# A change to a kernel

A Trainium2 kernel in Tile. Each change is traced through the code before it is run; then its result is given, and at the end why.

## The inputs

From the reference program:

~~~python
D_MODEL = 1024
BATCH = 1
SEQ = 1024
DEPTH = 1
DEC_BATCH = 8
DEC_SEQ = 4
PAST_LEN = 2048
PAGE_SIZE = 128
HEAD_DIM = 64
MIX_WIDTH = D_MODEL
ATT_WIDTH = MIX_WIDTH // 2
CONV_DIM = MIX_WIDTH - ATT_WIDTH
N_Q_HEADS = ATT_WIDTH // HEAD_DIM
N_KV_HEADS = 2
GQA_GROUP = N_Q_HEADS // N_KV_HEADS
CONV_GROUPS = CONV_DIM // HEAD_DIM
CONV_WIDTH = 3
WINDOW = 128
BLOCK = 128
N_BUCKETS = 32
MAX_DISTANCE = 128
D_FF = 2816
D_PLE = 256
RMS_EPS = 1e-6
IN_COLS = ATT_WIDTH + 2 * N_KV_HEADS * HEAD_DIM + 3 * CONV_DIM
NEG_INF = -1e30
kernel_name = "hybrid_swa_shortconv_macaron_decoder_step"
_drawn_inputs = setup_inputs
def setup_inputs(seed: int = 0) -> dict:
    key = jax.random.key(seed)
    ks = jax.random.split(key, 32)
    f32 = jnp.float32
    def nrm(k, shape, scale):
        return jax.random.normal(k, shape, f32) * scale
    def gain(k, shape):
        return 1.0 + 0.05 * jax.random.normal(k, shape, f32)
    win = min(WINDOW, PAST_LEN)
    D = D_MODEL
    return {
        "x_prompt": nrm(ks[0], (BATCH, SEQ, D), 1.0),
        "x_sample": nrm(ks[1], (DEC_BATCH, DEC_SEQ, D), 1.0),
        "p_prompt": nrm(ks[2], (DEPTH, BATCH, SEQ, D_PLE), 1.0),
        "p_sample": nrm(ks[3], (DEPTH, DEC_BATCH, DEC_SEQ, D_PLE), 1.0),
        "cache_k": nrm(ks[4], (DEPTH, DEC_BATCH, win, N_KV_HEADS, HEAD_DIM), 1.0),
        "cache_v": nrm(ks[5], (DEPTH, DEC_BATCH, win, N_KV_HEADS, HEAD_DIM), 1.0),
        "state_conv": nrm(ks[6], (DEPTH, DEC_BATCH, CONV_WIDTH - 1, CONV_DIM), 1.0),
        "rel_bias": nrm(ks[7], (N_BUCKETS, N_Q_HEADS), 0.5),
        "g_ffn1": gain(ks[8], (DEPTH, D)),
        "w1_gate": nrm(ks[9], (DEPTH, D, D_FF), D ** -0.5),
        "w1_up": nrm(ks[10], (DEPTH, D, D_FF), D ** -0.5),
        "w1_down": nrm(ks[11], (DEPTH, D_FF, D), D_FF ** -0.5),
        "g_mix": gain(ks[12], (DEPTH, D)),
        "w_in": nrm(ks[13], (DEPTH, D, IN_COLS), D ** -0.5),
        "q_norm": gain(ks[14], (DEPTH, HEAD_DIM)),
        "k_norm": gain(ks[15], (DEPTH, HEAD_DIM)),
        "sinks": nrm(ks[16], (DEPTH, N_Q_HEADS), 1.0),
        "w_conv": nrm(ks[17], (DEPTH, CONV_WIDTH, CONV_DIM), CONV_WIDTH ** -0.5),
        "w_out": nrm(ks[18], (DEPTH, MIX_WIDTH, D), MIX_WIDTH ** -0.5),
        "g_ffn2": gain(ks[19], (DEPTH, D)),
        "w2_gate": nrm(ks[20], (DEPTH, D, D_FF), D ** -0.5),
        "w2_up": nrm(ks[21], (DEPTH, D, D_FF), D ** -0.5),
        "w2_down": nrm(ks[22], (DEPTH, D_FF, D), D_FF ** -0.5),
        "g_ple": gain(ks[23], (DEPTH, D)),
        "w_ple_gate": nrm(ks[24], (DEPTH, D, D), D ** -0.5),
        "w_ple_proj": nrm(ks[25], (DEPTH, D_PLE, D), D_PLE ** -0.5),
    }
def setup_inputs(seed=0):
    import zlib
    import numpy as np
    out = dict(_drawn_inputs(seed))
    spreads = {}
    factors = {'q_norm': 8.0, 'sinks': 8.0, 'g_ffn2': 3.669, 'g_ple': 7.761}
    for name, (base, spread) in spreads.items():
        noise = np.random.default_rng([zlib.crc32(name.encode()), seed]).standard_normal(out[name].shape)
        drawn = base * np.exp(spread * noise) if base else spread * noise
        out[name] = __import__('jax').numpy.asarray(drawn.astype(out[name].dtype))
    for name, factor in factors.items():
        out[name] = (out[name] * factor).astype(out[name].dtype)
    return out
~~~

## The kernel

This version passes the check below. Parts that the changes do not touch are left out, as marked.

~~~python
from contextlib import ExitStack
import concourse.bass as bass
import concourse.tile as tile
from concourse import mybir
from concourse._compat import with_exitstack
F32 = mybir.dt.float32
F32R = mybir.dt.float32r
I32 = mybir.dt.int32
AF = mybir.ActivationFunctionType
ALU = mybir.AluOpType
AX = mybir.AxisListType
P = 128
D = 1024
KT = 8
SEQ = 1024
NS = 32
NT = 1056
NB = 8
FF = 22
EPS = 1e-6
NEG = -1e30
CS = [0, 384, 768]
CW = [384, 384, 288]
CT = [3, 3, 3]
# ... lines 25 to 31 stand in the diff
WC = 32
GQ, GK = 44, 45
SK, SKS = 46, 54
BD = 56
BO = 64
NVEC = 66
HALF = [slice(0, 64), slice(64, 128)]
ARENA = 49152
OPAT = [
    {1: 8448, 2: 10560, 3: 12672, 5: 14784, 6: 16896, 7: 19008, 4: 21120, 0: 35776},
    {1: 23232, 2: 25344, 3: 27456, 0: 29568, 4: 29568, 7: 35776},
]
# ... lines 44 to 57 stand in the diff
URAW = [42560, 43584]
URAW2 = [6144, 7168]
MIXAT = [0, 3072, 42560]
SLOT = [21504 + 1056 * i for i in range(9)] + [46720, 47776]
WOUT2 = [21504 + 2048 * i for i in range(4)]
@with_exitstack
def tile_decoder_layer(
    ctx, tc, xT, peT, vecs, ident_d, table, onehot, w1gu, w1d, win, wout, w2gu, w2d, wpp, wpg,
    kcT, vc, stT, yT, kwpT, vwp, cvp, kwsT, vws, cvs,
):
# ... lines 68 to 71 left out
    small = ctx.enter_context(tc.tile_pool(name="small", bufs=2))
    dram = ctx.enter_context(tc.tile_pool(name="dram", bufs=1, space=bass.MemoryType.DRAM))
# ... lines 74 to 77 left out
    def at(name, o, n, dt=F32, rows=P):
        assert o + n <= ARENA
        key = (name, o, n)
        if key not in placed:
            placed[key] = nc.alloc_sbuf_tensor_at(f"{name}_a{o}", [P, n], dt, offset=base + 4 * o).ap()
        return placed[key][:rows]
    xr = at("x", 0, KT * NT).rearrange("p (k t) -> p k t", k=KT)
    X = [xr[:, k] for k in range(KT)]
# ... lines 86 to 93 left out
    def psb(pool=None):
        return (pool or mm).tile([P, 512], F32, name="ps", tag="ps")
    now = [0]
# ... lines 97 to 106 left out
        while flag not in flags:
# ... lines 108 to 110 left out
    st = {"dma": 0, "split": 0, "done": 0, "end": 0}
# ... lines 112 to 120 left out
    def split_one():
        i = st["split"]
        pump_dma()
        raw = raws.pop(i)
        hi = at("whi", unit_at(i), 1024, F32R)
        lo = at("wlo", unit_at(i) + 1024, 1024, F32R)
        nc.scalar.copy(out=hi, in_=raw)
# ... lines 128 to 136 left out
        while i not in parts:
# ... lines 138 to 140 left out
    def wdone(i):
        assert i == st["done"], (i, st)
        parts.pop(i)
        st["done"] += 1
    def tick(split=True):
        now[0] += 1
        if split and can_split():
            split_one()
        while queue and min(queue)[0] <= now[0]:
            run_first()
    def drain():
        while queue:
            run_first()
    UNIT = {}
    def add_units(name, ap, n):
        UNIT[name] = len(units)
        for i in range(n):
            units.append(ap[i])
    add_units("win", win, 18)
    add_units("wout", wout, 8)
    add_units("wpg", wpg, 8)
# ... lines 162 to 168 stand in the diff
    ones = const.tile([P, 1], F32, name="ones")
    nc.vector.memset(ones, 1.0)
    nc.scalar.dma_start(out=vec, in_=vecs)
    nc.scalar.dma_start(out=ident, in_=ident_d)
    warm = wtile("warm", shape=[P, P])
    nc.vector.memset(warm, 0.0)
    wps = psb(sm)
    for _ in range(12):
        nc.tensor.matmul(wps[:, :P], lhsT=warm, rhs=warm, start=True, stop=True)
    xnh, xnl = [None] * 3, [None] * 3
    accs = [None] * 3
    rbs = {}
    def rsqrt_chain(*parts):
# ... lines 182 to 186 left out
        for _ in range(3):
# ... lines 188 to 194 left out
        rsqrt_chain((ms, y, small.tile([P, n], F32, name="nt", tag=f"nt{n}", bufs=1 if n > 6 else 2)))
    def tiles_of(c):
        return [(i, i * P, min(P, CW[c] - i * P)) for i in range(CT[c])]
    def cols(c):
# ... lines 199 to 205 stand in the diff
            sq = wtile("sq")
            nc.scalar.activation(out=sq[:, :W], in_=X[k][:, cols(c)], func=AF.Square)
            nc.gpsimd.tensor_tensor(out=accs[c], in0=accs[c], in1=sq[:, :W], op=ALU.add)
    def xn_tiles(c):
        W = CW[c]
# ... lines 211 to 217 stand in the diff
        nc.vector.scalar_tensor_tensor(out=xnl[c][k], in0=X[k][:, cols(c)], scalar=gc, in1=xnh[c][k].bitcast(F32), op0=ALU.mult, op1=ALU.subtract)
    def rb_of(name, s):
        if name not in rbs:
            rbs[name] = slot(s, [P, NT], F32, "rb")
        return rbs[name]
    def norm_r(c, name, s, d=2):
        W = CW[c]
        def stat():
            p2 = psb(sm)
            ms = small.tile([P, 3], F32, name="pms", tag="pms")
            r = small.tile([P, 3], F32, name="pr", tag="pr")
            nc.vector.memset(ms, 1.0)
            for i, o, n in tiles_of(c):
                nc.tensor.matmul(p2[:n, i:i + 1], lhsT=accs[c][:, o:o + n], rhs=ones, start=True, stop=True)
            nf = 3 if c < 2 else 2
            nc.vector.tensor_scalar(out=ms[:, :nf], in0=p2[:, :nf], scalar1=1.0 / D, scalar2=EPS, op0=ALU.mult, op1=ALU.add)
            if nf < 3:
                nc.vector.tensor_scalar(out=ms[:NS, 2:3], in0=p2[:NS, 2:3], scalar1=1.0 / D, scalar2=EPS, op0=ALU.mult, op1=ALU.add)
            small_chain(ms, r, 3)
            p3 = psb(sm)
            for i, o, n in tiles_of(c):
                nc.tensor.matmul(p3[:, o:o + n], lhsT=r[:n, i:i + 1].broadcast_to([n, P]), rhs=ident[:n, :n], start=True, stop=True)
            nc.scalar.copy(out=rb_of(name, s)[:, cols(c)], in_=p3[:, :W])
            flags.add((name, c))
        after(d, stat)
# ... lines 243 to 259 stand in the diff
    def split(hi, lo, src, neg=False):
        if neg:
            nc.scalar.activation(out=hi, in_=src, func=AF.Identity, scale=-1.0)
            nc.vector.scalar_tensor_tensor(out=lo, in0=src, scalar=-1.0, in1=hi.bitcast(F32), op0=ALU.mult, op1=ALU.subtract)
        else:
            nc.scalar.copy(out=hi, in_=src)
            nc.vector.tensor_tensor(out=lo, in0=src, in1=hi.bitcast(F32), op=ALU.subtract)
    wn_ = [0]
    def wload(gu, j):
        r = []
        for i in range(4):
            t = at("wr", WRAW + 512 * (wn_[0] % 6), 512)
            wn_[0] += 1
            nc.sync.dma_start(out=t, in_=gu[j, i])
            r.append(t)
        return r
    def whl(base):
        return at("wh", base, 512, F32R), at("wl", base + 512, 512, F32R)
    class Weights:
        def __init__(self, gu, j):
            r = wload(gu, j)
            s = [at("ws", WS + 512 * i, 512) for i in range(4)]
            add = nc.gpsimd.tensor_tensor
            add(out=s[0], in0=r[2], in1=r[3], op=ALU.add)
            add(out=s[1], in0=s[0], in1=r[0], op=ALU.add)
            add(out=s[2], in0=r[0], in1=r[2], op=ALU.add)
            add(out=s[3], in0=s[1], in1=r[1], op=ALU.add)
            self.of = {1: r[0], 2: r[1], 3: s[3], 4: r[3], 5: s[0], 6: s[1], 7: s[2]}
            self.w = {}
        def split(self, o):
            self.w[o] = whl(WAT[o])
            split(self.w[o][0], self.w[o][1], self.of[o])
        def __getitem__(self, o):
            return self.w[o]
    def lead_weights(gu, j):
        r = wload(gu, j)
        places = [WAT[6], WAT[7], WAT[3], WS] if j % 2 else [WAT[1], WAT[2], WAT[5], WAT[4]]
        w = []
        for i in range(4):
            w.append(whl(places[i]))
            nc.scalar.copy(out=w[i][0], in_=r[i])
            nc.vector.tensor_tensor(out=w[i][1], in0=r[i], in1=w[i][0].bitcast(F32), op=ALU.subtract)
# ... lines 302 to 309 stand in the diff
    def op_pair(c, o, part, kp):
        return op_t(c, o, part, kp).rearrange("p (k t) -> p k t", k=2)
    def op_k(c, o, part, k):
        return op_t(c, o, part, k // 2)[:, HH * (k % 2):HH * (k % 2 + 1)]
# ... lines 314 to 319 stand in the diff
                ks = slice(k * P, (k + 1) * P)
                last = k == 3
                bh, bl = op_k(self.ch, o, 0, k), op_k(self.ch, o, 1, k)
                nc.tensor.matmul(ps[:, :HH], lhsT=wh[:, ks], rhs=bh, start=(start and k == 0), stop=False, skip_group_check=True)
                nc.tensor.matmul(ps[:, :HH], lhsT=wl[:, ks], rhs=bh, start=False, stop=False, skip_group_check=True)
                nc.tensor.matmul(ps[:, :HH], lhsT=wh[:, ks], rhs=bl, start=False, stop=last, skip_group_check=True)
        def step(self, o):
            if o == 1:
                self.b = psb()
            elif o == 5:
                self.c = psb()
            elif o == 2:
                self.a = psb()
            ps = self.b if o in (1, 6, 7, 4) else self.c if o in (5, 3) else self.a
            self.product(o, ps, o in (1, 5, 2))
# ... lines 335 to 340 stand in the diff
                of.step(o)
    gn = [0]
    def g_tile():
# ... lines 344 to 359 stand in the diff
            nc.scalar.activation(out=th, in_=g, func=AF.Tanh, scale=0.5)
            nc.vector.scalar_tensor_tensor(out=g, in0=th, scalar=1.0, in1=g, op0=ALU.add, op1=ALU.mult)
        def out1(self):
            nc.scalar.copy(out=self.g[:, 0], in_=self.b[:, :HH])
        def out5(self):
            pass
        def out2(self):
            nc.vector.tensor_tensor(out=self.g[:, 0], in0=self.a[:, :HH], in1=self.g[:, 0], op=ALU.add)
            self.silu(0)
        def out6(self):
            nc.scalar.copy(out=self.g[:, 1], in_=self.b[:, :HH])
        def out7(self):
            self.u = wtile("u", shape=[P, HH])
            nc.vector.tensor_copy(out=self.u, in_=self.c[:, :HH])
            nc.vector.scalar_tensor_tensor(out=self.u, in0=self.b[:, :HH], scalar=-1.0, in1=self.u, op0=ALU.mult, op1=ALU.subtract)
        def out3(self):
            nc.vector.tensor_tensor(out=self.g[:, 1], in0=self.c[:, :HH], in1=self.g[:, 1], op=ALU.add)
            self.silu(1)
# ... lines 378 to 384 stand in the diff
            blocks = [(w[2 * row], (1, 0)[h]), (w[2 * row + 1], (2, 3)[h])]
            for bi, ((wh, wl), o) in enumerate(blocks):
                for k in range(4):
                    ks = slice(k * P, (k + 1) * P)
                    bh, bl = op_k(c, o, 0, k), op_k(c, o, 1, k)
                    first, last = bi == 0 and k == 0, bi == 1 and k == 3
                    nc.tensor.matmul(ps[:, :HH], lhsT=wh[:, ks], rhs=bh, start=first, stop=False)
                    nc.tensor.matmul(ps[:, :HH], lhsT=wl[:, ks], rhs=bh, start=False, stop=False)
                    nc.tensor.matmul(ps[:, :HH], lhsT=wh[:, ks], rhs=bl, start=False, stop=last)
            return ps
        for h in range(2):
            ps = halfmm(0, h)
            th = th_tile()
            nc.scalar.activation(out=th, in_=ps[:, :HH], func=AF.Tanh, scale=0.5)
            nc.vector.scalar_tensor_tensor(out=g[:, h], in0=th, scalar=1.0, in1=ps[:, :HH], op0=ALU.add, op1=ALU.mult)
            yield
        for h in range(2):
            ps = halfmm(1, h)
            nc.vector.tensor_tensor(out=g[:, h], in0=ps[:, :HH], in1=g[:, h], op=ALU.mult)
# ... lines 404 to 422 left out
    def n_stat(c):
# ... lines 424 to 428 left out
        rows = [(0, P), (P, P), (2 * P, HH - 2 * P)]
# ... lines 430 to 448 left out
    def split_op(c, o, kp, src, neg=False):
        split(op_pair(c, o, 0, kp), op_pair(c, o, 1, kp), src, neg)
    def n_y(c, kp, g, j):
# ... lines 452 to 456 left out
        for h in range(2):
            split_op(c, ((1, 0), (2, 3))[j][h], kp, block(c, 2 * kp + 4 * j, h))
    tmp3 = lambda name: wtile(name, shape=[P, 2, HH])
    def n_t5(c, kp):
        t = tmp3("nt1")
        nc.gpsimd.tensor_tensor(out=t, in0=block(c, 2 * kp, 0), in1=block(c, 2 * kp, 1), op=ALU.subtract)
        split_op(c, 5, kp, t)
    tcell = {}
    def n_t7(c, kp):
        t = tcell[c, kp] = tmp3("nt3")
        nc.gpsimd.tensor_tensor(out=t, in0=block(c, 2 * kp, 1), in1=block(c, 2 * kp + 4, 1), op=ALU.subtract)
        split_op(c, 7, kp, t, True)
    def n_t6(c, kp):
        t = tmp3("nt2")
        nc.gpsimd.tensor_tensor(out=t, in0=tcell[c, kp], in1=block(c, 2 * kp, 0), op=ALU.subtract)
        split_op(c, 6, kp, t)
        tcell[c, kp] = t
    def n_t4(c, kp):
        t = tmp3("nt4")
        nc.gpsimd.tensor_tensor(out=t, in0=tcell[c, kp], in1=block(c, 2 * kp + 4, 0), op=ALU.add)
# ... lines 477 to 483 stand in the diff
            for _ in lead_group(lead[j], j, c, g_tile()):
                for _ in range(per):
                    if bg:
                        bg.pop(0)()
                now[0] += 1
        n1 = len(bg)
        lead[1] = lead_weights(gu, 1)
        run(0, 0, -(-n1 // 8))
        run(1, 0, -(-n1 // 8))
        while bg:
            bg.pop(0)()
        for kp in range(2):
            for f in (n_t5, n_t7, n_t6, n_t4):
                bg.append(lambda f=f, kp=kp: f(0, kp))
        for kp in range(2):
            bg.append(lambda kp=kp: n_t5(1, kp))
        run(0, 1)
        lead[2] = lead_weights(gu, 2)
        run(1, 1)
        run(2, 0)
        while bg:
            bg.pop(0)()
        run(2, 1)
        w = Weights(gu, LEAD)
        for o in OPS:
            w.split(o)
        for kp in range(2):
            for f in (n_t7, n_t6, n_t4):
                f(1, kp)
        prev = None
# ... lines 514 to 616 stand in the diff
    def bias_table():
        tb = const.tile([33, 8], F32, name="tb")
        oh = wtile("oh", shape=[33, TBL])
        nc.gpsimd.dma_start(out=tb, in_=table)
        nc.gpsimd.dma_start(out=oh, in_=onehot)
        ps = psb(sm)
        nc.tensor.matmul(ps[:8, :TBL], lhsT=tb, rhs=oh, start=True, stop=True)
        t = wtile("tbv", shape=[8, TBL])
        nc.vector.tensor_copy(out=t, in_=ps[:8, :TBL])
        nc.gpsimd.dma_start(out=tb_d, in_=t)
        flat = tb_d.rearrange("h m -> (h m)")
        nc.gpsimd.dma_start(out=rep_d, in_=flat.unsqueeze(0).broadcast_to([P, PITCH]))
    pv = peT.rearrange("p (k t) -> p k t", k=2)
    PL = 14784
    praw = [at("praw", PL + 1056 * k, 1056) for k in range(2)]
    ph = [at("peh", PL + 2112 + 1056 * k, 1056, F32R) for k in range(2)]
    pl = [at("pel", PL + 4224 + 1056 * k, 1056, F32R) for k in range(2)]
    qraw = [at("wppr", PL + 6336 + 1024 * k, 1024) for k in range(2)]
    qh = [at("wpph", PL + 8384 + 1024 * k, 1024, F32R) for k in range(2)]
    ql = [at("wppl", PL + 10432 + 1024 * k, 1024, F32R) for k in range(2)]
# ... lines 637 to 673 left out
    steps0 = chunk0_steps(G1)
    for k in range(KT):
        n_square(0, k)
    steps0.pop(0)()
# ... lines 678 to 680 left out
    while steps0:
        steps0.pop(0)()
    lw1 = lead_weights(w1gu, 0)
    for k in range(KT):
        nc.sync.dma_start(out=chunk(k, 1), in_=xin[:, k, HC:NT])
# ... lines 686 to 688 left out
    for m in range(4, 8):
        for c in range(2):
            pe_group(m, c)
    for k in range(KT):
# ... lines 693 to 720 stand in the diff
    ks = [slot(0, [P, 1056], F32R, "ks0"), slot(10, [P, 1056], F32R, "ks1")]
    kend = at("kend", 31520, 160)
    vtm = slot(1, [P, 8, P], F32, "vtm")
    vsm = at("vsm", 44864, P, rows=NS)
# ... lines 725 to 727 left out
    misc = at("misc", 31008, 512)
# ... lines 729 to 731 left out
    sst = at("sst", 14592, 64).rearrange("p (i b s) -> p i b s", i=4, b=8)
    rep_f = rep_d.rearrange("q m -> (q m)")
    rows = rep_f[127:127 + 127 * (PITCH - 1)].rearrange("(q r) -> q r", r=PITCH - 1)
    lastrow = rep_f[127 + 127 * (PITCH - 1):]
    for h in range(8):
        o = h * TBL
        nc.gpsimd.dma_start(out=bias[h // 4][:127, h % 4], in_=rows[:, o:o + 256])
# ... lines 739 to 751 left out
        W = CW[c]
        kg = wtile("kg")
        sq = wtile("ksq")
        nc.vector.tensor_tensor(out=kg[:, :W], in0=ps[:, :W], in1=rbc("nm", c), op=ALU.mult)
# ... lines 756 to 787 left out
        W = CW[c]
        vT = wtile("vT")
        nc.vector.tensor_tensor(out=vT[:, :W], in0=ps[:, :W], in1=rbc("nm", c), op=ALU.mult)
# ... lines 791 to 807 left out
        W = CW[c]
        sq = wtile("qsq")
        z = wtile("qz")
        nc.vector.tensor_tensor(out=z[:, :W], in0=ps[:, :W], in1=rbc("nm", c), op=ALU.mult)
# ... lines 812 to 841 left out
    def block_tasks(b):
        c, qo = b // 3, (b % 3) * P
        k0 = (b - 1) * P if b else 0
        kw = 256 if b else P
        bo_ = 256 - kw
        S, PT, cell = [None, None], [None, None], {}
        def split():
            qh = slot(8, [P, 4, 2, P], F32R, "qh")
            ql = at("ql", 31008, 512, F32R).rearrange("p (i q) -> p i q", i=4)
            cell["q"] = qh, ql
            for kv in range(2):
                own, other = HALF[kv], HALF[1 - kv]
                q = mix[c][own, :, qo:qo + P][:, 0:4]
                nc.scalar.copy(out=qh[own, :, kv], in_=q)
                nc.scalar.copy(out=qh[other, :, kv], in_=q)
                nc.vector.tensor_tensor(out=ql[own], in0=q, in1=qh[own, :, kv].bitcast(F32), op=ALU.subtract)
# ... lines 858 to 878 left out
        def softmax(kv):
# ... lines 880 to 885 left out
            nm = small.tile([P, 4], F32, name="nm", tag="nm")
# ... lines 887 to 913 left out
    def sample_tasks():
        S, PT = [None, None], [None, None]
        def scores(kv):
# ... lines 917 to 931 left out
            nm = small.tile([P, 1], F32, name="snm", tag="snm")
# ... lines 933 to 970 left out
        for d, fn in lst:
            after(t0 + d, fn)
    for c in range(3):
        ps = proj(U0, c)
# ... lines 975 to 978 left out
        ps = proj(U0 + 1, c)
# ... lines 980 to 997 left out
        for d, fn in lst:
# ... lines 999 to 1002 left out
    def half():
# ... lines 1004 to 1006 left out
    def proj2(u, c):
        wh, wl = wget(u)
        ps = psb()
        W = CW[c]
        for k in range(KT):
            ks = slice(k * P, (k + 1) * P)
# ... lines 1013 to 1019 left out
        W = CW[c]
# ... lines 1021 to 1092 left out
        ps = proj(UO + m, c)
# ... lines 1094 to 1098 left out
    steps0 = chunk0_steps(G2)
    lw2 = None
    order = [(m, c) for m0 in (0, 4) for c in (0, 1) for m in range(m0, m0 + 4)] + [(m, 2) for m in range(KT)]
    for m, c in order:
        if (m, c) == (0, 1):
            while st["split"] < 26:
                split_one()
            load_xm(range(5, KT))
# ... lines 1107 to 1109 left out
        tick()
        if c == 1:
            n_square(0, m)
            nc.sync.dma_start(out=xs_d[:, m, 0:HC], in_=X[m][:, 0:HC])
        if c == 2:
            n_square(1, m)
            nc.sync.dma_start(out=xs_d[:, m, HC:NT], in_=X[m][:, HC:NT])
            if steps0:
                steps0.pop(0)()
# ... lines 1119 to 1141 stand in the diff
    def ple_proj(m):
        pproj[m] = at("pp", SLOT[m % 6], NT)
        nc.sync.dma_start(out=pproj[m], in_=pp_d[:, m])
    def ple_gate(m, c):
        pgate[m, c] = proj(UG + m, c)
        tick()
    def ple(m, c):
        W = CW[c]
        psg = pgate.pop((m, c))
        th = wtile("pth")
        nc.vector.tensor_tensor(out=th[:, :W], in0=psg[:, :W], in1=rbc("np", c), op=ALU.mult)
        nc.scalar.activation(out=th[:, :W], in_=th[:, :W], func=AF.Tanh, scale=0.5)
        t = wtile("pt")
        nc.vector.scalar_tensor_tensor(out=t[:, :W], in0=th[:, :W], scalar=1.0, in1=pproj[m][:, cols(c)], op0=ALU.add, op1=ALU.mult)
        x = X[m][:, cols(c)]
        nc.vector.scalar_tensor_tensor(out=x, in0=t[:, :W], scalar=0.5, in1=x, op0=ALU.mult, op1=ALU.add)
        nc.sync.dma_start(out=yT[:, m * NT + CS[c]:m * NT + CS[c] + W], in_=x)
# ... lines 1159 to 1190 left out
def kernel(**inputs):
# ... lines 1192 to 1199 left out
    arrays["xT"] = xt.reshape(P, KT * NT)
    pall = np.concatenate([a["p_prompt"].reshape(SEQ, 256), a["p_sample"].reshape(NS, 256)])
    arrays["peT"] = pall.T.reshape(2, P, SEQ + NS).transpose(1, 0, 2).reshape(P, 2 * (SEQ + NS))
    vec = np.zeros((P, NVEC), f)
    for o, n in ((G1, "g_ffn1"), (GM, "g_mix"), (G2, "g_ffn2"), (GP, "g_ple")):
        vec[:, o:o + 8] = a[n][0].reshape(8, P).T
    vec[:, WC:WC + 12] = a["w_conv"][0].reshape(3, 4, P).transpose(2, 1, 0).reshape(P, 12)
    vec[:, GQ] = np.tile(a["q_norm"][0], 2)
    vec[:, GK] = np.tile(a["k_norm"][0], 2)
    vec[:, SK:SK + 8] = a["sinks"][0][None]
    vec[:, SKS:SKS + 2] = np.repeat(a["sinks"][0].reshape(2, 4).T, NS, axis=0)
    row = np.arange(P)
    vec[:, BD:BD + 8] = np.where((row[:, None] // 4) % 8 == np.arange(8)[None], 0.0, NEG)
    vec[:, BO:BO + 2] = row[:, None] // 64 == np.arange(2)[None]
    arrays["vecs"] = vec
    arrays["ident"] = np.eye(P, dtype=f)
    arrays["table"] = np.concatenate([a["rel_bias"], np.full((1, 8), NEG, f)])
    arrays["onehot"] = _onehot()
    def ffn_in(g, u):
# ... lines 1219 to 1225 stand in the diff
    heads = [np.concatenate([w[:, i * 64:(i + 1) * 64], w[:, (i + 4) * 64:(i + 5) * 64]], axis=1) for i in range(4)]
    order = [w[:, 512:640], w[:, 640:768], *heads]
    for i in range(4):
        order += [w[:, o + i * P:o + (i + 1) * P] for o in (1280, 1792, 768)]
    arrays["win"] = _cols(np.concatenate(order, axis=1))
    w = a["w_out"][0]
    rows = [w[h * 64:(h + 1) * 64] for i in range(4) for h in (i, i + 4)] + [w[512:]]
    arrays["wout"] = _cols(np.concatenate(rows))
    arrays["w2gu"] = ffn_in("w2_gate", "w2_up")
    arrays["w2d"] = ffn_out("w2_down")
    arrays["wpp"] = a["w_ple_proj"][0].reshape(2, P, D)
    arrays["wpg"] = _cols(a["w_ple_gate"][0])
    arrays["kcT"] = a["cache_k"][0].reshape(NB, P, P).transpose(2, 0, 1).reshape(P, NB * P)
    arrays["vc"] = a["cache_v"][0].reshape(NB, P, P).transpose(1, 0, 2).reshape(P, NB * P)
    arrays["stT"] = a["state_conv"][0].reshape(NB, 2, 4, P).transpose(3, 2, 0, 1).reshape(P, 64)
    arrays = {f"in_{k}_dram": np.ascontiguousarray(v) for k, v in arrays.items()}
    nc = _bacc.Bacc("TRN2", target_bir_lowering=False, num_devices=1)
    args = [nc.dram_tensor(n, v.shape, F32, kind="ExternalInput").ap() for n, v in arrays.items()]
    outs = [(P, KT * (SEQ + NS)), (P, P), (P, P), (P, 4, 2), (P, NB, P), (NB, P, P), (P, 4, 16)]
    args += [nc.dram_tensor(f"out_{i}_dram", s, F32, kind="ExternalOutput").ap() for i, s in enumerate(outs)]
# ... lines 1246 to 1260 left out
~~~

## The check

Each version is built for the chip and then run in the instruction-level simulator with its race detector on. The run must end, and the outputs must be finite and agree with the reference within bounds. A version can fail by a data race, a semaphore race, a deadlock, NaN or inf, wrong values, a read of memory that it has not written, or a refusal by the build. The simulator fills memory that was never written with NaN and refuses most reads of bytes that still belong to an earlier tile. Tile gives a tile its slot at its first write; tiles of one tag take their slots in the order in which the code first writes them, while other ready work may be reordered; a deadlock over slots is found when the kernel is built.

## Change 1, to the kernel above

~~~diff
--- before.py
+++ after.py
@@ -25,7 +25,6 @@
 HC = 528
 HH = 264
 LEAD = 3
-HT = 11
 TBL = 383
 PITCH = 8 * TBL
 G1, GM, G2, GP = 0, 8, 16, 24
@@ -44,14 +43,29 @@
 WAT = {5: 31680, 4: 32704, 6: 33728, 7: 34752, 1: 37888, 2: 38912, 3: 39936}
 WS = 40960
 WRAW = 43008
-GAT, NG = 46080, 3
-THAT = 47664
-HAT = [8448, 16896, 25344]
-DWAT = [40960, 31680]
-STAGE = [35904 + 384 * i for i in range(13)] + [45184 + 384 * i for i in range(9)]
+GAT, NG = 46080, 5
+THAT = 48720
+PAIRS = 11
+UNITS = (1, 2, 3, 5, 6, 7, 4)
+PAIRAT = [
+    {1: 8448, 5: 9504, 2: 10560, 6: 11616, 3: 12672, 4: 13728, 7: 14784},
+    {1: 15840, 5: 16896, 7: 17952, 2: 19008, 6: 20064, 3: 21120, 4: 22176},
+    {1: 23232, 5: 24288, 2: 25344, 6: 26400, 7: 27456, 3: 28512, 4: 29568},
+    {1: 30624, 5: 35776, 7: 36832, 2: 44800, 6: 45856, 3: 46912, 4: 47968},
+]
+DWAT = {5: 31680, 4: 32704, 6: 33728, 7: 34752, 1: 37888, 2: 38656, 3: 39424}
+DWS = 40960
+DRAW = 42496
+FRAG = [1056 * k + 528 for k in (0, 4, 1, 5, 2, 6, 3)]
+FRAG10 = [44800, 35776, 36304, 36832, 37360, 30624, 31152]
+FLUSH = [
+    (0, 0, 1), (1, 0, 2), (2, 0, 3), (3, 0, 3), (0, 1, 4), (1, 2, 5), (2, 3, 6), (3, 3, 6), (0, 4, 7),
+    (1, 5, 8), (2, 6, 9), (3, 6, 9), (0, 7, 10), (1, 8, 11), (2, 9, 11), (3, 9, 11), (0, 10, 11),
+]
+KORD = (1, 5, 2, 6, 3, 7, 0, 4)
 XNAT = [
-    [35904 + 768 * k for k in range(6)] + [45184, 45952],
     [8448 + 768 * k for k in range(8)],
+    [38976, 35904, 45184, 37440, 39744, 36672, 45952, 38208],
     [16896 + 576 * k for k in range(8)],
 ]
 UAT = [40512, 14848, 31680, 33728]
@@ -162,7 +176,8 @@
     xin = xT.rearrange("p (k t) -> p k t", k=KT)
     xs_d = dram.tile([P, KT, NT], F32, name="xs_d")
     xm_d = dram.tile([P, KT, NT], F32, name="xm_d")
-    hd = dram.tile([FF, P, NT], F32, name="hd")
+    hd = dram.tile([4, P, NT], F32, name="hd")
+    hop = dram.tile([PAIRS, 7, P, NT], F32, name="hop")
     pp_d = dram.tile([P, KT, NT], F32, name="pp_d")
     vec = const.tile([P, NVEC], F32, name="vec")
     ident = const.tile([P, P], F32, name="ident")
@@ -199,7 +214,7 @@
         return slice(CS[c], CS[c] + CW[c])
     def square(c, k):
         W = CW[c]
-        if k == 0:
+        if k == KORD[0]:
             accs[c] = at("acc", SLOT[10] + CS[c], W)
             nc.scalar.activation(out=accs[c], in_=X[k][:, cols(c)], func=AF.Square)
         else:
@@ -211,7 +226,7 @@
         xnh[c] = [at("xnh", o, W, F32R) for o in XNAT[c]]
         xnl[c] = [at("xnl", o + W, W, F32R) for o in XNAT[c]]
     def prep(c, k, g):
-        if k == 0:
+        if k == KORD[0]:
             xn_tiles(c)
         gc = vec[:, g + k:g + k + 1]
         nc.scalar.activation(out=xnh[c][k], in_=X[k][:, cols(c)], func=AF.Identity, scale=gc)
@@ -243,17 +258,17 @@
     def rbc(name, c):
         need((name, c))
         return rbs[name][:, CS[c]:CS[c] + CW[c]]
-    def mm_group(ps, W, pairs, before=None):
+    def mm_group(ps, W, pairs):
         n = len(pairs)
         for k, (wh, wl, xh, xl) in enumerate(pairs):
             nc.tensor.matmul(ps[:, :W], lhsT=wh, rhs=xh, start=(k == 0), stop=False)
             nc.tensor.matmul(ps[:, :W], lhsT=wl, rhs=xh, start=False, stop=False)
             nc.tensor.matmul(ps[:, :W], lhsT=wh, rhs=xl, start=False, stop=(k == n - 1))
-    def proj(u, c, mid=None):
+    def proj(u, c):
         wh, wl = wget(u)
         ps = psb()
         W = CW[c]
-        pairs = [(wh[:, k * P:(k + 1) * P], wl[:, k * P:(k + 1) * P], xnh[c][k], xnl[c][k]) for k in range(KT)]
+        pairs = [(wh[:, k * P:(k + 1) * P], wl[:, k * P:(k + 1) * P], xnh[c][k], xnl[c][k]) for k in KORD]
         mm_group(ps, W, pairs)
         return ps
     OPS = (1, 5, 2, 6, 7, 3, 4)
@@ -302,8 +317,8 @@
         return w
     def op_at(c, o):
         if c == 1 and o in (5, 6):
-            k0 = 4 * (o - 5)
-            return [[(k0 + 2 * part + kp) * NT for kp in range(2)] for part in range(2)]
+            k0 = 2 * (o - 5)
+            return [[(k0 + part + 4 * kp) * NT for kp in range(2)] for part in range(2)]
         return [[OPAT[c][o] + 1056 * part + 528 * kp for kp in range(2)] for part in range(2)]
     def op_t(c, o, part, kp):
         return at(f"b{'hl'[part]}{o}_{c}", op_at(c, o)[part][kp], 2 * HH, F32R)
@@ -314,6 +329,7 @@
     class Quad:
         def __init__(self, w, c):
             self.w, self.ch, self.follow = w, c, None
+            self.then = {}
         def product(self, o, ps, start):
             wh, wl = self.w[o]
             for k in range(4):
@@ -335,6 +351,12 @@
             getattr(self, f"out{o}")()
             if self.follow:
                 self.follow.split(o)
+            for fn in self.then.get(o, ()):
+                fn()
+            for _ in range(2):
+                if hops:
+                    hops.pop(0)()
+    hops = []
     def segment(q, p):
         for o, of in ((1, q), (5, q), (7, p), (2, q), (6, q), (3, p), (4, p)):
             if of:
@@ -344,16 +366,60 @@
         t = at("g", GAT + 528 * (gn[0] % NG), 528).rearrange("p (i t) -> p i t", i=2)
         gn[0] += 1
         return t
-    tn = [0]
     def th_tile():
-        t = at("th", THAT + HH * (tn[0] % 2), HH)
-        tn[0] += 1
+        t = at("th", THAT, HH)
         return t
+    def hop_frag(frags, i, o, n, name):
+        return at(name, frags[i] + o, n, F32R)
+    def hop_steps(pr, c, src, frags):
+        cell = {}
+        sub, add = ALU.subtract, ALU.add
+        pool = nc.gpsimd.tensor_tensor
+        def t1():
+            e, o = cell["s"] = src()
+            cell["a"], cell["b"] = tmp3("hta"), tmp3("htb")
+            pool(out=cell["a"][:, 0], in0=e[:, 0], in1=e[:, 1], op=sub)
+            pool(out=cell["b"][:, 0], in0=e[:, 1], in1=o[:, 1], op=sub)
+        def t2():
+            e, o = cell["s"]
+            pool(out=cell["a"][:, 1], in0=cell["b"][:, 0], in1=e[:, 0], op=sub)
+            pool(out=cell["b"][:, 1], in0=cell["a"][:, 1], in1=o[:, 0], op=add)
+        e0 = [hop_frag(frags, 0, HH * part, HH, "sge") for part in range(2)]
+        two = [[hop_frag(frags, 1 + 2 * i + part, 0, HC, "sg") for part in range(2)] for i in range(3)]
+        v2 = lambda t: t.rearrange("p (i t) -> p i t", i=2)
+        def dst(u, n, part):
+            o = part * HC + c * HH
+            return hop[pr, u:u + n, :, o:o + HH].rearrange("u p t -> p u t")
+        def store(i):
+            for part in range(2):
+                nc.sync.dma_start(out=dst(1 + 2 * i, 2, part), in_=v2(two[i][part]).bitcast(F32))
+        def store_e():
+            for part in range(2):
+                nc.sync.dma_start(out=hop[pr, 0, :, part * HC + c * HH:part * HC + (c + 1) * HH], in_=e0[part].bitcast(F32))
+        return [
+            t1, t2,
+            lambda: split(e0[0], e0[1], cell["s"][0][:, 0]),
+            lambda: split(v2(two[0][0]), v2(two[0][1]), cell["s"][1]),
+            store_e,
+            lambda: split(v2(two[1][0]), v2(two[1][1]), cell["a"]),
+            lambda: store(0),
+            lambda: split(v2(two[2][0]), v2(two[2][1]), cell["b"], True),
+            lambda: store(1),
+            lambda: store(2),
+        ]
+    gs = {}
+    def from_ring(pr, c):
+        return lambda: (gs.pop((2 * pr, c)), gs.pop((2 * pr + 1, c)))
+    def from_hd(pr, c):
+        t = [tmp3("hd0"), tmp3("hd1")]
+        for i in range(2):
+            nc.sync.dma_start(out=t[i].rearrange("p i t -> p (i t)"), in_=hd[2 * pr + i, :, c * HC:(c + 1) * HC])
+        return lambda: t
     class GateUp(Quad):
         def __init__(self, w, j, c):
             super().__init__(w, c)
             self.j = j
-            self.g = g_tile()
+            self.g = gs[j, c] = g_tile()
         def silu(self, i):
             th = th_tile()
             g = self.g[:, i]
@@ -378,7 +444,8 @@
             nc.gpsimd.tensor_tensor(out=self.g[:, 1], in0=self.g[:, 1], in1=self.u, op=ALU.mult)
         def out4(self):
             nc.vector.scalar_tensor_tensor(out=self.g[:, 0], in0=self.b[:, :HH], scalar=-1.0, in1=self.g[:, 0], op0=ALU.mult, op1=ALU.mult)
-            nc.sync.dma_start(out=hd[self.j, :, self.ch * HC:(self.ch + 1) * HC], in_=self.g.rearrange("p i t -> p (i t)"))
+            if self.j < 4:
+                nc.sync.dma_start(out=hd[self.j, :, self.ch * HC:(self.ch + 1) * HC], in_=self.g.rearrange("p i t -> p (i t)"))
     def lead_group(w, j, c, g):
         def halfmm(row, h):
             ps = psb()
@@ -477,7 +544,7 @@
         split_op(c, 4, kp, t, True)
     def chunk0_steps(g):
         return [lambda: n_stat(0)] + [lambda kp=kp, j=j: n_y(0, kp, g, j) for j in range(2) for kp in range(2)]
-    def gate_up(gu, g, lw, steps, before_end):
+    def gate_up(gu, g, lw, steps, down):
         lead = {0: lw}
         bg = list(steps)
         def run(j, c, per=1):
@@ -514,103 +581,134 @@
         for j in range(LEAD, FF):
             for c in range(2):
                 q = GateUp(w, j, c)
-                if c and j + 1 < FF:
-                    q.follow = w = Weights(gu, j + 1)
+                if c:
+                    q.follow = w = Weights(gu, j + 1) if j + 1 < FF else down.weights(0)
+                assert not hops
+                if j >= 6 and j % 2 == 0:
+                    hops.extend(hop_steps(j // 2 - 1, c, from_ring(j // 2 - 1, c), FRAG))
+                elif j in (5, 7):
+                    hops.extend(hop_steps((j - 5) // 2, c, from_hd((j - 5) // 2, c), FRAG))
+                if j == FF - 1:
+                    down.first(q)
                 segment(q, prev)
                 prev = q
-                before_end(j, c)
-        segment(None, prev)
-    def h_hi(c, q):
-        return at("hh", HAT[c] + 2 * q * CW[c], CW[c], F32R)
-    def h_lo(c, q):
-        return at("hl", HAT[c] + (2 * q + 1) * CW[c], CW[c], F32R)
-    def h_raw(c, q):
-        return at("hr", HAT[c] + (2 * q + 1) * CW[c], CW[c])
-    def h_load(q, c, t):
-        nc.sync.dma_start(out=t, in_=hd[q, :, CS[c]:CS[c] + CW[c]])
-    def h_split(c, q, t):
-        hi, lo = h_hi(c, q), h_lo(c, q)
-        nc.scalar.copy(out=hi, in_=t)
-        nc.vector.tensor_tensor(out=lo, in0=t, in1=hi.bitcast(F32), op=ALU.subtract)
-    class DownProj:
+                if j == 8 and c == 1 and gu is w1gu:
+                    bias_table()
+        return prev
+    dn_ = [0]
+    class DownWeights(Weights):
+        def __init__(self, dn, row, p0, p1):
+            n = self.n = (p1 - p0) * P
+            r = []
+            for i in range(4):
+                t = at("dr", DRAW + 384 * (dn_[0] % 6), 384)[:, :n]
+                dn_[0] += 1
+                nc.sync.dma_start(out=t, in_=dn[row, i, :, p0 * P:p1 * P])
+                r.append(t)
+            s = [at("dws", DWS + 384 * i, 384)[:, :n] for i in range(4)]
+            add = nc.gpsimd.tensor_tensor
+            add(out=s[0], in0=r[2], in1=r[3], op=ALU.add)
+            add(out=s[1], in0=s[0], in1=r[0], op=ALU.add)
+            add(out=s[2], in0=r[0], in1=r[2], op=ALU.add)
+            add(out=s[3], in0=s[1], in1=r[1], op=ALU.add)
+            self.of = {1: r[0], 2: r[1], 3: s[3], 4: r[3], 5: s[0], 6: s[1], 7: s[2]}
+            self.w = {}
+        def split(self, o):
+            b = DWAT[o]
+            self.w[o] = at("vh", b, 384, F32R)[:, :self.n], at("vl", b + 384, 384, F32R)[:, :self.n]
+            split(self.w[o][0], self.w[o][1], self.of[o])
+    def unit(pr, o, dt=F32R):
+        return at("pair", PAIRAT[pr % 4][o], NT, dt)
+    class DownQuad(Quad):
+        def __init__(self, w, c, flush, done):
+            super().__init__(w, c)
+            self.row, self.p0, self.p1 = flush
+            self.done = done
+        def product(self, o, ps, start):
+            wh, wl = self.w[o]
+            n = self.p1 - self.p0
+            for i in range(n):
+                ks = slice(i * P, (i + 1) * P)
+                u = unit(self.p0 + i, o)
+                bh, bl = (u[:, part * HC + self.ch * HH:part * HC + (self.ch + 1) * HH] for part in range(2))
+                nc.tensor.matmul(ps[:, :HH], lhsT=wh[:, ks], rhs=bh, start=(start and i == 0), stop=False, skip_group_check=True)
+                nc.tensor.matmul(ps[:, :HH], lhsT=wl[:, ks], rhs=bh, start=False, stop=False, skip_group_check=True)
+                nc.tensor.matmul(ps[:, :HH], lhsT=wh[:, ks], rhs=bl, start=False, stop=(i == n - 1), skip_group_check=True)
+        def put(self, ps, up, h):
+            o = self.ch * HC + h * HH
+            x = X[self.row + 4 * up][:, o:o + HH]
+            nc.vector.scalar_tensor_tensor(out=x, in0=ps[:, :HH], scalar=(0.25, -0.25)[up], in1=x, op0=ALU.mult, op1=ALU.add)
+        def out1(self):
+            self.put(self.b, 0, 0)
+        def out5(self):
+            pass
+        def out2(self):
+            self.put(self.a, 0, 0)
+        def out6(self):
+            self.put(self.b, 0, 1)
+        def out7(self):
+            self.put(self.b, 1, 1)
+            self.put(self.c, 1, 1)
+        def out3(self):
+            self.put(self.c, 0, 1)
+        def out4(self):
+            self.put(self.b, 1, 0)
+            now[0] += 1
+            if self.done:
+                self.done()
+    class Down:
         def __init__(self, dn, src, hook):
             self.dn, self.src, self.hook = dn, src, hook
-            self.w = {}
-            self.pre = {}
-        def wload(self, i):
-            half, m = divmod(i, KT)
-            o = DWAT[i % 2]
-            hi, lo = at("dwh", o, HT * P, F32R), at("dwl", o + HT * P, HT * P, F32R)
-            raw = at("dwr", o + 2 * HT * P, HT * P)
-            nc.sync.dma_start(out=raw, in_=self.dn[half, m])
-            nc.scalar.copy(out=hi, in_=raw)
-            nc.vector.tensor_tensor(out=lo, in0=raw, in1=hi.bitcast(F32), op=ALU.subtract)
-            self.w[i] = (hi, lo)
-        def early(self, j, c):
-            if j == FF - 3 and c == 1:
-                for q in range(10):
-                    o = q * NT + HC if q < 8 else THAT + 2 * HH + 384 * (q - 8)
-                    self.pre[q] = at("hr", o, CW[0])
-                    h_load(q, 0, self.pre[q])
-            if j == FF - 1 and c == 0:
-                self.wload(0)
-            if j == FF - 1 and c == 1:
-                for q in range(10):
-                    h_split(0, q, self.pre[q])
-                h_load(10, 0, h_raw(0, 10))
-                h_split(0, 10, h_raw(0, 10))
-        def inplace(self, c):
-            for q in range(HT):
-                t = h_raw(c, q)
-                h_load(q, c, t)
-                h_split(c, q, t)
-        def load_x(self, m):
-            nc.sync.dma_start(out=X[m], in_=self.src[:, m])
-        def stage(self, c):
-            self.pre = {}
-            for q in range(HT):
-                t = at("hr", STAGE[q + (HT if c == 1 else 0)], CW[0])[:, :CW[c]]
-                h_load(HT + q, c, t)
-                self.pre[c, q] = t
-        def staged(self, c):
-            for q in range(HT):
-                h_split(c, q, self.pre[c, q])
-        def group(self, i, c):
-            wh, wl = self.w[i]
-            m = i % KT
-            ps = psb()
-            W = CW[c]
-            pairs = [(wh[:, q * P:(q + 1) * P], wl[:, q * P:(q + 1) * P], h_hi(c, q), h_lo(c, q)) for q in range(HT)]
-            mm_group(ps, W, pairs)
-            x = X[m][:, cols(c)]
-            nc.vector.scalar_tensor_tensor(out=x, in0=ps[:, :W], scalar=0.25, in1=x, op0=ALU.mult, op1=ALU.add)
-            tick()
-        def run(self):
-            self.inplace(1)
-            self.load_x(0)
-            self.load_x(1)
-            self.wload(1)
-            self.inplace(2)
-            for m in range(2, KT):
-                self.load_x(m)
-            pre = {}
-            for i in range(2 * KT):
-                for c in range(3):
-                    self.group(i, c)
-                    if i == KT - 1:
-                        self.pre = pre[c]
-                        self.staged(c)
-                        if c == 0:
-                            self.stage(2)
-                            pre[2] = self.pre
-                    if i >= KT:
-                        self.hook(i - KT, c)
-                if i + 2 < 2 * KT:
-                    self.wload(i + 2)
-                if i == 2:
-                    for c in (0, 1):
-                        self.stage(c)
-                        pre[c] = self.pre
+        def weights(self, i):
+            return DownWeights(self.dn, *FLUSH[i])
+        def load(self, pr, *ops):
+            for o in ops:
+                nc.gpsimd.dma_start(out=unit(pr, o), in_=hop[pr, UNITS.index(o)])
+        def load_x(self, *rows):
+            for m in rows:
+                nc.sync.dma_start(out=X[m], in_=self.src[:, m])
+        def first(self, q):
+            ld = self.load
+            if q.ch == 0:
+                q.then = {
+                    1: [lambda: ld(0, 1, 5)], 5: [lambda: ld(0, 7), lambda: ld(1, 1)], 2: [lambda: ld(0, 2, 6)],
+                    6: [lambda: ld(1, 5, 7)], 7: [lambda: ld(1, 2, 6)], 3: [lambda: ld(0, 3, 4)], 4: [lambda: ld(1, 3, 4)],
+                }
+            else:
+                q.then = {
+                    5: [lambda: self.load_x(0, 4)], 3: [lambda: self.load_x(1, 5), lambda: ld(2, 1, 5, 2, 6)],
+                    4: [lambda: ld(2, 7, 3, 4), lambda: self.load_x(2, 6, 3, 7)],
+                }
+        def run(self, prev):
+            w = prev.follow
+            last_use = {}
+            for i, (row, p0, p1) in enumerate(FLUSH):
+                for pr in range(p0, p1):
+                    last_use[pr] = i
+            last_row = {f[0]: i for i, f in enumerate(FLUSH)}
+            for i, f in enumerate(FLUSH):
+                nxt = None
+                for c in range(2):
+                    if c == 0 and i + 1 < len(FLUSH):
+                        nxt = self.weights(i + 1)
+                    done = (lambda r=f[0], c=c: self.hook(r, c)) if last_row[f[0]] == i else None
+                    q = DownQuad(w, c, f, done)
+                    if c:
+                        q.follow = nxt
+                        for pr in range(f[1], f[2]):
+                            if last_use[pr] == i and pr + 4 < PAIRS:
+                                for o in UNITS:
+                                    q.then.setdefault(o, []).append(lambda pr=pr, o=o: self.load(pr + 4, o))
+                    if i in (1, 2) and c == 0:
+                        hops.extend(hop_steps(10, i - 1, from_ring(10, i - 1), FRAG10))
+                    segment(q, prev)
+                    prev = q
+                    if i == 2 and c:
+                        while hops:
+                            hops.pop(0)()
+                        self.load(3, 1, 5, 7, 2, 6, 3, 4)
+                w = nxt
+            segment(None, prev)
     tb_d = dram.tile([8, TBL], F32, name="tb_d")
     rep_d = dram.tile([P, PITCH], F32, name="rep_d")
     bs_d = dram.tile([P, 2, 132], F32, name="bs_d")
@@ -693,28 +791,33 @@
         n_square(1, k)
     def chunk1_steps(g):
         return [lambda: n_stat(1)] + [lambda kp=kp, j=j: n_y(1, kp, g, j) for j in range(2) for kp in range(2)]
-    def mid_hook(m, c):
-        square(c, m)
-        if c == 0:
-            prep(0, m, GM)
-        if c == 2:
-            nc.sync.dma_start(out=xm_d[:, m], in_=X[m])
-        if m == 6 and c == 2:
-            st["end"] = 2
-        if m == KT - 1:
-            norm_r(c, "nm", 9, 4 if c < 2 else 2)
-            if c:
-                prep(c, m, GM)
-            if c < 2:
-                for k in range(KT - 1):
-                    prep(c + 1, k, GM)
-    dp = DownProj(w1d, xin, mid_hook)
-    def at_end(j, c):
-        if j == 8 and c == 1:
-            bias_table()
-        dp.early(j, c)
-    gate_up(w1gu, G1, lw1, chunk1_steps(G1), at_end)
-    dp.run()
+    def norm_hook(g, name, end, xm):
+        def hook(r, ch):
+            rows = (r, r + 4)
+            for m in rows:
+                for c in ((0,), (1, 2))[ch]:
+                    square(c, m)
+                if ch == 0:
+                    prep(0, m, g)
+                else:
+                    if xm:
+                        nc.sync.dma_start(out=xm_d[:, m], in_=X[m])
+                    if r in (1, 2):
+                        prep(1, m, g)
+            if r == 3 and ch == 1:
+                st["end"] = end
+            if r == 0:
+                if ch == 0:
+                    norm_r(0, name, 9, 1)
+                else:
+                    for c in (1, 2):
+                        norm_r(c, name, 9, c + 1)
+                        for k in KORD:
+                            if c == 2 or k % 4 in (0, 3):
+                                prep(c, k, g)
+        return hook
+    dp = Down(w1d, xin, norm_hook(GM, "nm", 2, True))
+    dp.run(gate_up(w1gu, G1, lw1, chunk1_steps(G1), dp))
     st["end"] = 26
     mix = [at("mix", MIXAT[c], KT * CW[c]).rearrange("p (k w) -> p k w", k=KT) for c in range(3)]
     U0 = UNIT["win"]
@@ -1119,23 +1222,9 @@
             if m == 4:
                 lw2 = lead_weights(w2gu, 0)
     drain()
-    def ple_hook(m, c):
-        square(c, m)
-        if c == 0:
-            prep(0, m, GP)
-        if m == 6 and c == 2:
-            st["end"] = 28
-        if m == KT - 1:
-            norm_r(c, "np", 9, 4 if c < 2 else 2)
-            if c:
-                prep(c, m, GP)
-            if c < 2:
-                for k in range(KT - 1):
-                    prep(c + 1, k, GP)
     rbs.clear()
-    dp = DownProj(w2d, xs_d, ple_hook)
-    gate_up(w2gu, G2, lw2, chunk1_steps(G2), dp.early)
-    dp.run()
+    dp = Down(w2d, xs_d, norm_hook(GP, "np", 28, False))
+    dp.run(gate_up(w2gu, G2, lw2, chunk1_steps(G2), dp))
     st["end"] = 34
     UG = UNIT["wpg"]
     pgate, pproj = {}, {}
@@ -1219,7 +1308,8 @@
         both = np.stack([_cols(a[g][0]), _cols(a[u][0])], axis=1)
         return both.reshape(FF, 2, P, 2, 512).transpose(0, 1, 3, 2, 4).reshape(FF, 4, P, 512)
     def ffn_out(d):
-        return a[d][0].reshape(2, HT, P, KT, P).transpose(0, 3, 2, 1, 4).reshape(2, KT, P, HT * P)
+        t = a[d][0].reshape(PAIRS, 2, P, 2, 4, P)
+        return t.transpose(4, 3, 1, 2, 0, 5).reshape(4, 4, P, PAIRS * P)
     arrays["w1gu"] = ffn_in("w1_gate", "w1_up")
     arrays["w1d"] = ffn_out("w1_down")
     w = a["w_in"][0]
~~~

### Trace

1. Hunks in order.
- Constants: `HT`, `HAT`, `STAGE` go. `NG` becomes 5, `THAT` 48720. New `PAIRAT`, `DWS`, `DRAW`, `FRAG`, `FRAG10`, `FLUSH`, `KORD`; `DWAT` is replaced. `XNAT` rows are rearranged.
- DRAM: `hd` shrinks to 4 rows, new `hop` holds 11 pairs of 7 operands.
- `square`, `prep`, `proj` follow `KORD`; `op_at` changes the rows for operands 5 and 6.
- `Quad` gains `then` and pops two `hops` per step; `hop_steps` builds down-projection operands from g tiles.
- `GateUp` keeps g in `gs`; `out4` stores only j < 4.
- `gate_up` hands over to the down weights; `DownProj` becomes `DownWeights`, `DownQuad`, `Down`.
- `norm_hook` replaces both hooks; `ffn_out` re-lays the weights.

2. Space and legality. The last pair operand is 47968 + 1056 = 49024, under `ARENA` 49152. The g ring ends at 46080 + 5·528 = 48720, and th ends at 48984. `DRAW` ends at 42496 + 6·384 = 44800, where `FRAG10[0]` starts. The gpsimd operations read SBUF only, and `put` has a single PSUM input. All of these are legal.

3. Does the g ring of 5 lose a tile too early? Tiles are taken in the order (j,0), (j,1). At (8,0) the hop reads (6,0) and (7,0). The current tile is number n, and (6,0) is n − 4, so it is another slot. (7,0) got its step 4 in the segment of (7,1). Ten hop steps fit in 7 steps × 2 pops, so the last reader of g is emitted before (8,1) takes the slot of (6,0). `assert not hops` holds as well.

4. Do the first down weights overwrite gate weights still in use? At (21,1), `down.weights(0)` is created after the segment (21,0), (20,1), so every split of the j = 21 weights is emitted and `WS` is free. `split(o)` then runs after step o of the last reader. `DWAT[2]` = 38656..39424 touches the old regions 1 and 2, both already read by step 2; `DWAT[3]` = 39424..40192 touches regions 2 and 3, read by step 3. This handover closes.

5. When are the sums of `DownWeights` consumed? `self.of = {... 3: s[3], ... 7: s[2]}`, with every instance using the same four tiles `DWS + 384 * i`, not a ring. `split(o)` is called from `Quad.step`: `if self.follow: self.follow.split(o)`. The quad that has `follow` is c = 1. `segment` does `(1, q), (5, q), (7, p), (2, q), (6, q), (3, p), (4, p)`. So in a quad's own segment only splits 1, 5, 2, 6 are emitted; 7, 3 and 4 come in the next segment, where it is p.

6. By hand, first trip. Quad (21,1) has `follow` = w0, for `FLUSH[0]` = (0,0,1), n = 128. Its segment splits w0[1], w0[5], w0[2], w0[6]. `run(prev)` starts; i = 0, c = 0 executes `nxt = self.weights(i + 1)` before `segment(q, prev)`. That constructor, for (1,0,2) with n = 256, writes s[0]..s[3] at 40960, 41344, 41728, 42112. Next, `segment(q, prev)` runs step 7 of (21,1) and calls w0.split(7), which reads s[2] at 41728; its first 128 columns now hold r[0] + r[2] of row 1, pair 0, instead of row 0. Step 3 reads s[3] at 42112, equally replaced.

7. Could a scheduler order save it? Both names resolve to the same placed tensor, key ("dws", offset, 384). The new add is traced before the split, so the split is a read after that write and must see the new sum. The raw ring gives no help: r[3] for operand 4 survives, since 4 raws of w1 take slots after it in a ring of 6, but s[2] and s[3] have one place each.

8. Middle and last trips. At flush 7, c = 0, weights(8) is built while splits 7 and 3 of w7 are pending from quad (6,1). Same clobber. At flush 16 there is no weights(17), so only w16 is right; flushes 0 to 15 all use foreign weights in products 7 and 3. The gate loop avoids this, since it builds at c = 1, after the pending splits.

9. Effect. Product 7 is accumulated into `self.b` and used by `put(self.b, 1, 1)` and later `out4`; product 3 goes to `put(self.c, 0, 1)`. The Strassen-like cancellation fails, so three of the four X blocks, all but the one `out2` and `out1` form, take finite wrong terms of ordinary size. Both feed-forward layers do this.

10. Does `prep` tread on live pairs? `FLUSH[13]` = (1,8,11) is row 1's last. Its c = 0 `done` runs at step (4,p), when c = 1 still owes steps 7, 3 and 4. `prep(0, 5, g)` writes xnl at 8448 + 3840 + 384 = 12672..13056. Pair 8, slot 0, unit 3 starts at 12672, and its hi part for chunk 1 is 12936..13200. So 120 columns are replaced before step 3 of (13,1) reads them: a second, later fault, also finite wrong values. prep(0,1) at 9216..9984 touches only units 1 and 5, already read.

11. Accumulators `acc` at 47776..48832 overlap slot 3 units; pair 7 there is last read at flush 12, and the first square is at 13, closing that.

12. Remaining places: `load(pr + 4, o)` is issued after the last step on that unit, and pair 3 loads only after `while hops` empties and the g tiles are popped, so the bytes are free. `ffn_out` gives shape (4, 4, P, 1408), matching `dn[row, i, :, p0 * P:p1 * P]`.

13. Ranking. The overwritten sums are met first, at flush 0, on every legal schedule; the xnl overlap follows at flush 13. All bytes read have been written and dependencies by address order the accesses, so neither NaN nor an unordered access is expected. The forecast is outputs that are finite and wrong.

Verdict before the run: it gives wrong values (chance of passing: 4 in 100).

### Result

The version read memory that it had not written, or went out of bounds.

~~~text
RuntimeError: Attempt to read data for sbuf tensor pair_a12672_6131 (id: 285) accessed memory that's potentially conflicting with
  - xnl_a12672_8549 (line 96, id: 338)
~~~

## Trying a fix

Step 10 found this fault: `pair_a12672` is unit 3 of pair 8, and `xnl_a12672` is the low part of row 5 in `XNAT[0]`. Row 5 needs bytes already read. The sums overwritten in step 6 remain a separate fault, so that build must move to the second chunk.

~~~diff
--- before.py
+++ after.py
@@ -65,5 +65,5 @@
 KORD = (1, 5, 2, 6, 3, 7, 0, 4)
 XNAT = [
-    [8448 + 768 * k for k in range(8)],
+    [8448 + 768 * k for k in (0, 1, 2, 3, 5, 4, 6, 7)],
     [38976, 35904, 45184, 37440, 39744, 36672, 45952, 38208],
     [16896 + 576 * k for k in range(8)],
@@ -690,5 +690,5 @@
                 nxt = None
                 for c in range(2):
-                    if c == 0 and i + 1 < len(FLUSH):
+                    if c and i + 1 < len(FLUSH):
                         nxt = self.weights(i + 1)
                     done = (lambda r=f[0], c=c: self.hook(r, c)) if last_row[f[0]] == i else None
~~~

Row 5 moves to 11520..12288, inside units 2 and 6, which flush 13 has finished reading when `prep(0, 5, g)` is emitted. Row 4 takes 12288..13056 only at flush 16. Building at the second chunk leaves `s[2]`, `s[3]` and the raws intact through splits 7, 3 and 4. No space total changes. The main risk is a further fault in the second layer or in left-out mixer lines, hidden until now; a pass is more likely than not. Chance of passing: 72 in 100.

The patched version passed the check.

The pass confirms that both edits together clear the refusal and give outputs within bounds; the patched version was not run on a chip. Neither edit was run alone, so the run does not prove that the move of `weights(i + 1)` was needed. The patch cures the overlap by address, with no added order, and gives up building the next weights one segment earlier. The printed lines show no other place to mend.

## Why change 1 failed

The deciding rule is the check's: most reads of bytes that still belong to another tile are refused, product 3's read here among them. As traced, the order in change 1 puts the low part of gain-scaled X into product 3, so a chip would likely be harmed too (not run).

The chunk 0 `prep` in the hook stood before, but `XNAT[0]` lay at 35904 and up, clear of chunk 0's `HAT` region 8448 to 16896.

The trace in hindsight. Step 10 found the exact overlap but closed it as "also finite wrong values"; step 13 then ranked the weight sums first because they occur at flush 0. The assumption was that the earlier fault shows first. Wrong values are seen only when outputs are compared, after the run; the check's stated refusal of bytes that belong to another tile stops the run at the read itself. `at` keys on `(name, o, n)`, so `pair` and `xnl` are distinct tensors on one address, while `dws` is one tensor rewritten and trips nothing. Step 13's "All bytes read have been written" holds, but its forecast of outputs that are finite and wrong left out that ownership rule.

Steps 5 to 8 hold by the code, but no run shows their fault by itself. The patched version does not have it: `if c and i + 1 < len(FLUSH):` builds the next weights after the chunk 0 segment emitted the pending splits.

To carry over. When a new hook writes tiles over buffers a lagging software pipeline still reads, list the steps each quad owes at the moment the hook fires. When two faults are found, rank first the one that stops the run at a read over one that only spoils outputs.
